# Bank assignment and engine hand-off around the second mixer's output norm, the router counts and the first expert's gather

A Trainium2 kernel in raw Bass, reviewed for correctness before it was run.

## The reference

~~~python
import jax, jax.numpy as jnp
from jax import lax
import numpy as np
D_MODEL = 1024
BATCH = 1
SEQ = 256
DEPTH = 2
GMLP_GROUPS = 8
GMLP_GROUP_DIM = 64
GMLP_WIDTH = GMLP_GROUPS * GMLP_GROUP_DIM
CHUNK = 128
MLA_HEADS = 8
QK_NOPE_DIM = 64
QK_ROPE_DIM = 32
V_HEAD_DIM = 64
Q_LORA_RANK = 384
KV_LORA_RANK = 256
QK_HEAD_DIM = QK_NOPE_DIM + QK_ROPE_DIM
MLA_WIDTH = MLA_HEADS * V_HEAD_DIM
ROPE_THETA = 10000.0
Q_BLOCK = 128
IN_SPLITS = (
    GMLP_WIDTH,
    2 * GMLP_WIDTH,
    2 * GMLP_WIDTH + Q_LORA_RANK,
    2 * GMLP_WIDTH + Q_LORA_RANK + KV_LORA_RANK,
    2 * GMLP_WIDTH + Q_LORA_RANK + KV_LORA_RANK + QK_ROPE_DIM,
    2 * GMLP_WIDTH + Q_LORA_RANK + KV_LORA_RANK + QK_ROPE_DIM + D_MODEL,
)
IN_TOTAL = 2 * GMLP_WIDTH + Q_LORA_RANK + KV_LORA_RANK + QK_ROPE_DIM + 2 * D_MODEL
DENSE_FF = 2752
N_EXPERTS = 8
TOP_K = 2
EXPERT_FF = 3584
MOE_BLOCK = 128
N_DENSE = (DEPTH + 1) // 2
N_MOE = DEPTH // 2
EPS = 1e-6
kernel_name = "hybrid_gmlp_mla_moe_block"
def rms_norm(x, g):
    xf = x.astype(jnp.float32)
    y = xf * lax.rsqrt(jnp.mean(xf * xf, axis=-1, keepdims=True) + EPS)
    return (y * g.astype(jnp.float32)).astype(x.dtype)
def layer_norm(x, g, b):
    xf = x.astype(jnp.float32)
    mu = jnp.mean(xf, axis=-1, keepdims=True)
    xc = xf - mu
    y = xc * lax.rsqrt(jnp.mean(xc * xc, axis=-1, keepdims=True) + EPS)
    return (y * g.astype(jnp.float32) + b.astype(jnp.float32)).astype(x.dtype)
def rope_tables(positions, dtype):
    inv_freq = 1.0 / (ROPE_THETA ** (jnp.arange(0, QK_ROPE_DIM, 2, dtype=jnp.float32) / QK_ROPE_DIM))
    ang = positions.astype(jnp.float32)[..., None] * inv_freq
    return jnp.cos(ang).astype(dtype), jnp.sin(ang).astype(dtype)
def rope(x, cos, sin):
    x1, x2 = jnp.split(x, 2, axis=-1)
    return jnp.concatenate([x1 * cos - x2 * sin, x2 * cos + x1 * sin], axis=-1)
def gmlp_spatial_gating(u, v, ln_g, ln_b, w_s, b_s):
    B, S, _ = u.shape
    u = jax.nn.gelu(u, approximate=False)
    v = layer_norm(jax.nn.gelu(v, approximate=False), ln_g, ln_b)
    vc = v.reshape(B, S // CHUNK, CHUNK, GMLP_GROUPS, GMLP_GROUP_DIM)
    causal = jnp.tril(jnp.ones((CHUNK, CHUNK), dtype=bool))
    ws = jnp.where(causal[None], w_s, jnp.zeros((), w_s.dtype))
    z = jnp.einsum('gts,bcsgd->bctgd', ws, vc) + b_s.T[None, None, :, :, None]
    return u * z.reshape(B, S, GMLP_WIDTH)
def mla_attention(c_q, c_kv, k_rope, cos, sin, q_norm, w_uq, kv_norm, w_ukv):
    B, S, _ = c_q.shape
    q = (rms_norm(c_q, q_norm) @ w_uq).reshape(B, S, MLA_HEADS, QK_HEAD_DIM)
    q_nope, q_pe = jnp.split(q, [QK_NOPE_DIM], axis=-1)
    q_pe = rope(q_pe, cos[:, :, None, :], sin[:, :, None, :])
    kv = (rms_norm(c_kv, kv_norm) @ w_ukv).reshape(B, S, MLA_HEADS, QK_NOPE_DIM + V_HEAD_DIM)
    k_nope, v = jnp.split(kv, [QK_NOPE_DIM], axis=-1)
    k_pe = rope(k_rope, cos, sin)[:, :, None, :]
    q = jnp.concatenate([q_nope, q_pe], axis=-1)
    k = jnp.concatenate([k_nope, jnp.broadcast_to(k_pe, (B, S, MLA_HEADS, QK_ROPE_DIM))], axis=-1)
    scale = QK_HEAD_DIM ** -0.5
    kpos = jnp.arange(S)
    def attend(i):
        q0 = i * Q_BLOCK
        qb = lax.dynamic_slice_in_dim(q, q0, Q_BLOCK, axis=1)
        s = jnp.einsum('bqhd,bkhd->bhqk', qb, k).astype(jnp.float32) * scale
        qpos = q0 + jnp.arange(Q_BLOCK)
        s = jnp.where(kpos[None, :] <= qpos[:, None], s, -jnp.inf)
        p = jax.nn.softmax(s, axis=-1).astype(v.dtype)
        return jnp.einsum('bhqk,bkhd->bqhd', p, v)
    o = lax.map(attend, jnp.arange(S // Q_BLOCK))
    return jnp.moveaxis(o, 0, 1).reshape(B, S, MLA_WIDTH)
def hybrid_mixer(h, cos, sin, w_in, gln_g, gln_b, g_ws, g_bs, q_norm, w_uq, kv_norm, w_ukv,
                 w_branch_a, w_branch_b, w_out):
    proj = h @ w_in
    u, v, c_q, c_kv, k_rope, gate_a, gate_b = jnp.split(proj, IN_SPLITS, axis=-1)
    y_a = gmlp_spatial_gating(u, v, gln_g, gln_b, g_ws, g_bs) @ w_branch_a
    y_b = mla_attention(c_q, c_kv, k_rope, cos, sin, q_norm, w_uq, kv_norm, w_ukv) @ w_branch_b
    merged = jax.nn.sigmoid(gate_a) * y_a + jax.nn.sigmoid(gate_b) * y_b
    return merged @ w_out
def swiglu(h, w_gate, w_up, w_down):
    return (jax.nn.silu(h @ w_gate) * (h @ w_up)) @ w_down
def moe_swiglu(h, w_router, b_router, w1, w3, w2):
    B, S, D = h.shape
    N = B * S
    xt = h.reshape(N, D)
    logits = (xt @ w_router + b_router).astype(jnp.float32)
    top_val, top_idx = lax.top_k(logits, TOP_K)
    gates = jax.nn.softmax(top_val, axis=-1).astype(h.dtype)
    A = N * TOP_K
    flat_e = top_idx.reshape(A).astype(jnp.int32)
    flat_tok = jnp.arange(A, dtype=jnp.int32) // TOP_K
    flat_g = gates.reshape(A)
    order = jnp.argsort(flat_e)
    se, stok, sg = flat_e[order], flat_tok[order], flat_g[order]
    counts = jnp.bincount(flat_e, length=N_EXPERTS).astype(jnp.int32)
    padded = ((counts + MOE_BLOCK - 1) // MOE_BLOCK) * MOE_BLOCK
    start = jnp.cumsum(counts) - counts
    pend = jnp.cumsum(padded)
    pstart = pend - padded
    dest = pstart[se] + (jnp.arange(A, dtype=jnp.int32) - start[se])
    n_blocks = (A + MOE_BLOCK - 1) // MOE_BLOCK + N_EXPERTS
    P = n_blocks * MOE_BLOCK
    buf_tok = jnp.full((P,), N, dtype=jnp.int32).at[dest].set(stok)
    buf_g = jnp.zeros((P,), h.dtype).at[dest].set(sg)
    block_e = jnp.minimum(
        jnp.searchsorted(pend, jnp.arange(n_blocks, dtype=jnp.int32) * MOE_BLOCK, side='right'),
        N_EXPERTS - 1)
    x_pad = jnp.concatenate([xt, jnp.zeros((1, D), h.dtype)], axis=0)
    def run_block(args):
        tok, e = args
        xb = x_pad[tok]
        hb = jax.nn.silu(xb @ w1[e]) * (xb @ w3[e])
        return hb @ w2[e]
    yb = lax.map(run_block, (buf_tok.reshape(n_blocks, MOE_BLOCK), block_e))
    yb = yb.reshape(P, D) * buf_g[:, None]
    out = jnp.zeros((N + 1, D), h.dtype).at[buf_tok].add(yb)[:N]
    return out.reshape(B, S, D)
def setup_inputs(seed: int = 0) -> dict:
    key = jax.random.key(seed)
    ks = iter(jax.random.split(key, 32))
    L, D = DEPTH, D_MODEL
    def nrm(shape, scale):
        return jax.random.normal(next(ks), shape, jnp.float32) * scale
    return {
        "x": nrm((BATCH, SEQ, D), 1.0),
        "c": nrm((BATCH, D), 1.0),
        "positions": jnp.broadcast_to(jnp.arange(SEQ, dtype=jnp.int32)[None, :], (BATCH, SEQ)),
        "ada_w": nrm((L, D, 6 * D), D ** -0.5),
        "ada_b": nrm((L, 6 * D), 0.02),
        "norm_mix_pre": 1.0 + nrm((L, D), 0.05),
        "norm_mix_post": 1.0 + nrm((L, D), 0.05),
        "norm_ffn_pre": 1.0 + nrm((L, D), 0.05),
        "norm_ffn_post": 1.0 + nrm((L, D), 0.05),
        "w_in": nrm((L, D, IN_TOTAL), D ** -0.5),
        "gmlp_ln_g": 1.0 + nrm((L, GMLP_WIDTH), 0.05),
        "gmlp_ln_b": nrm((L, GMLP_WIDTH), 0.02),
        "gmlp_ws": nrm((L, GMLP_GROUPS, CHUNK, CHUNK), CHUNK ** -0.5),
        "gmlp_bs": 1.0 + nrm((L, GMLP_GROUPS, CHUNK), 0.02),
        "mla_q_norm": 1.0 + nrm((L, Q_LORA_RANK), 0.05),
        "mla_w_uq": nrm((L, Q_LORA_RANK, MLA_HEADS * QK_HEAD_DIM), Q_LORA_RANK ** -0.5),
        "mla_kv_norm": 1.0 + nrm((L, KV_LORA_RANK), 0.05),
        "mla_w_ukv": nrm((L, KV_LORA_RANK, MLA_HEADS * (QK_NOPE_DIM + V_HEAD_DIM)), KV_LORA_RANK ** -0.5),
        "w_branch_a": nrm((L, GMLP_WIDTH, D), GMLP_WIDTH ** -0.5),
        "w_branch_b": nrm((L, MLA_WIDTH, D), MLA_WIDTH ** -0.5),
        "w_out": nrm((L, D, D), D ** -0.5),
        "ffn_w_gate": nrm((N_DENSE, D, DENSE_FF), D ** -0.5),
        "ffn_w_up": nrm((N_DENSE, D, DENSE_FF), D ** -0.5),
        "ffn_w_down": nrm((N_DENSE, DENSE_FF, D), DENSE_FF ** -0.5),
        "moe_router": nrm((N_MOE, D, N_EXPERTS), D ** -0.5),
        "moe_router_bias": nrm((N_MOE, N_EXPERTS), 0.01),
        "moe_w1": nrm((N_MOE, N_EXPERTS, D, EXPERT_FF), D ** -0.5),
        "moe_w3": nrm((N_MOE, N_EXPERTS, D, EXPERT_FF), D ** -0.5),
        "moe_w2": nrm((N_MOE, N_EXPERTS, EXPERT_FF, D), EXPERT_FF ** -0.5),
    }
def reference(x, c, positions, ada_w, ada_b, norm_mix_pre, norm_mix_post, norm_ffn_pre, norm_ffn_post,
              w_in, gmlp_ln_g, gmlp_ln_b, gmlp_ws, gmlp_bs, mla_q_norm, mla_w_uq, mla_kv_norm, mla_w_ukv,
              w_branch_a, w_branch_b, w_out, ffn_w_gate, ffn_w_up, ffn_w_down,
              moe_router, moe_router_bias, moe_w1, moe_w3, moe_w2):
    cos, sin = rope_tables(positions, x.dtype)
    c_act = jax.nn.silu(c)
    for l in range(DEPTH):
        mod = (c_act @ ada_w[l] + ada_b[l])[:, None, :]
        sh_m, sc_m, g_m, sh_f, sc_f, g_f = jnp.split(mod, 6, axis=-1)
        h = rms_norm(x, norm_mix_pre[l]) * (1 + sc_m) + sh_m
        y = hybrid_mixer(h, cos, sin, w_in[l], gmlp_ln_g[l], gmlp_ln_b[l], gmlp_ws[l], gmlp_bs[l],
                         mla_q_norm[l], mla_w_uq[l], mla_kv_norm[l], mla_w_ukv[l],
                         w_branch_a[l], w_branch_b[l], w_out[l])
        x = x + g_m * rms_norm(y, norm_mix_post[l])
        h = rms_norm(x, norm_ffn_pre[l]) * (1 + sc_f) + sh_f
        if l % 2 == 0:
            j = l // 2
            y = swiglu(h, ffn_w_gate[j], ffn_w_up[j], ffn_w_down[j])
        else:
            j = l // 2
            y = moe_swiglu(h, moe_router[j], moe_router_bias[j], moe_w1[j], moe_w3[j], moe_w2[j])
        x = x + g_f * rms_norm(y, norm_ffn_post[l])
    return x
_drawn_inputs = setup_inputs
def setup_inputs(seed=0):
    import zlib
    import numpy as np
    out = dict(_drawn_inputs(seed))
    spreads = {}
    factors = {'mla_q_norm': 5.888, 'gmlp_ln_b': 2.67}
    for name, (base, spread) in spreads.items():
        noise = np.random.default_rng([zlib.crc32(name.encode()), seed]).standard_normal(out[name].shape)
        drawn = base * np.exp(spread * noise) if base else spread * noise
        out[name] = __import__('jax').numpy.asarray(drawn.astype(out[name].dtype))
    for name, factor in factors.items():
        out[name] = (out[name] * factor).astype(out[name].dtype)
    return out
~~~

## The kernel before

This version failed with a data race:

~~~text
PsumBankConflict: PSUM bank conflict (core 0): Activation READ(ps) and the earlier DVE READ(ps) both use PSUM bank 3, partitions 0-31, and nothing orders them: the earlier instruction is DVE instruction #523 and engine Activation is only synchronized with DVE instructions through #518. Two engines may not access one 2048-byte PSUM bank within the same 32-partition quadrant at the same time, reads included and whether or not their bytes overlap (here partitions 0-127 on DVE and 0-127 on Activation): the bank is one single-ported RAM per partition and the hardware does not arbitrate. On trn2 the NEFF runs to completion and NRT reports TRAINIUM_NC_ERROR_TYPE_PSUM_COLLISION (NRT_EXEC_COMPLETED_WITH_ERR, code 1004), a colliding read can return corrupted data and a colliding Activation or DVE write is mostly dropped; measured for every pairing of a PE write, an Activation read or write and a DVE read or write in one block, clean across quadrants and across banks. Order the two with a semaphore wait, or put them on different banks. (neuron-cc's scheduler fences such pairs, in a pass concourse does not run; Tile serializes the accesses to each PSUM bank.)
Prior Instruction I-4826 : DVE TensorTensor wait:S[y_full]>=3 out=[dt.float32@r2_set:[[2048, 128], [1, 1024]]] in=[dt.float32@ps_set+1536:[[4096, 128], [1, 1024]], dt.float32@gate_m_set:[[1024, 128], [1, 1024]]] op=AluOpType.mult  update:S[v_step]++1
[cut]
~~~

Parts that the change does not touch are left out, as marked.

~~~python
from contextlib import ExitStack
import numpy as np
import concourse.bass as bass
from concourse import mybir
P = 128
D = 1024
SEQ = 256
T = SEQ // P
K = D // P
L = 2
GROUPS, GDIM = 8, 64
GW = GROUPS * GDIM
HEADS, NOPE, ROPE, VD = 8, 64, 32, 64
QKD = NOPE + ROPE
QR, KVR = 384, 256
QC, KC = QR // P, KVR // P
LATC = QC + KC
HALF = ROPE // 2
THETA = 10000.0
FF_DENSE = 2752
FT = (FF_DENSE + P - 1) // P
FG = FT // 2
LASTROW = (FT * P - FF_DENSE)
EXPERTS = 8
FF_EXP = 3584
GRP = 512
NG = FF_EXP // GRP
SPARE = 3
ITEMS = EXPERTS + SPARE
CH = 2048
NRAW, NSPLIT = 7, 3
PER_ITEM = 6 * NG
EPS = 1e-6
NEG = -1.0e30
FIRST_W = 2
SETUP = 10 + SPARE + HALF
# ... lines 37 to 39 left out
ALU = mybir.AluOpType
ACT = mybir.ActivationFunctionType
AX = mybir.AxisListType.X
SH_M, SC_M, G_M, SH_F, SC_F, G_F = range(6)
COL_C = 0
COL_ADA = COL_C + K
COL_NORM = COL_ADA + L * 6 * K
COL_QN = COL_NORM + L * 2 * K
COL_KVN = COL_QN + L * QC
COL_BS = COL_KVN + L * KC
COL_WR = COL_BS + L * GROUPS
COL_POST = COL_WR + K * EXPERTS
COLS = COL_POST + L * 2 * K
GATE_ORDER = ("ga0", "gb0", "ga1", "ab0", "gb1", "ab1", "ga2", "gb2", "ab2", "ga3", "gb3", "ab3")
UNIT_ORDER = (0, 2, 3, 1, 4, 5)
UNIT_AT = {u: i for i, u in enumerate(UNIT_ORDER)}
# ... lines 56 to 73 left out
WEIGHTS = mixer_chunks(0) + ffn_chunks() + mixer_chunks(1)
CHUNK = {name: s for s, (name, _, _, _) in enumerate(WEIGHTS)}
NW = len(WEIGHTS)
M0, F0, M1 = 0, len(mixer_chunks(0)), len(mixer_chunks(0)) + len(ffn_chunks())
ADA_FIRST = [(0, SH_M), (0, SC_M)]
ADA_AT = [(0, SC_F, M0 + 13), (0, G_M, M0 + 18), (0, SH_F, M0 + 22),
          (1, SH_M, F0), (1, SC_M, F0 + 6), (0, G_F, F0 + 12), (1, G_M, F0 + 21),
          (1, SH_F, M1), (1, SC_F, M1 + 13), (1, G_F, M1 + 18)]
ADA = ADA_FIRST + [(l, v) for l, v, _ in ADA_AT]
# ... lines 83 to 94 left out
STREAM = stream()
RAW_OF = {(kind, n, q): r for r, (kind, n, q) in enumerate(STREAM)}
NR = len(STREAM)
GATES = [(l, v) for l, v in ADA if v in (G_M, G_F)]
# ... lines 99 to 104 left out
def item_order(first):
    out = []
    for g in range(NG):
        out += [(spot(kind, g, h, first), kind, g, h, False) for kind in ("w1", "w3") for h in range(2)]
        if g:
            out += [(spot("w2", g - 1, h), "w2", g - 1, h, False) for h in range(2)]
        elif not first:
            out += [(spot("w2", -1, h), "w2", NG - 1, h, True) for h in range(2)]
    return out
LAST = [(PER_ITEM - 2 + h, "w2", NG - 1, h, False) for h in range(2)]
DRAIN = (7, 0, 1, 2)
Y_BANK = [(3, 5), (3, 5), (3, 5)]
X_BANKS = [(0, 1, 2, 3)] * 4
R_BANK = (0, 5)
RAW_BANK = (1, 3)
QT_BANK, KT_BANK = (1, 2, 3, 4), (5, 6, 0, 1)
S_BANK = {0: 2, 2: 3, 3: 4, 1: 5, 4: 0, 5: 1}
PT_BANK = {0: 2, 2: 3, 3: 4, 1: 5, 4: 4, 5: 5}
BR_BANK = (0, 1, 6, 4)
GATE_BANK = {"ga0": 6, "gb0": 3, "ga1": 3, "gb1": 6, "ga2": 3, "gb2": 6, "ga3": 3, "gb3": 6}
AB_BANK = ((5, 0), (1, 2))
def build(nc, A, out):
    with ExitStack() as ctx:
        def sb(name, shape, dt=f32):
            return ctx.enter_context(nc.sbuf_tensor(name, shape, dt))
        def sem(name):
            return ctx.enter_context(nc.semaphore(name))
        raw = sb("raw", [P, NRAW, CH])
        hi = sb("hi", [P, NSPLIT, CH], f32r)
        lo = sb("lo", [P, NSPLIT, CH], f32r)
        x = sb("x_tok", [P, T, D])
        r2 = sb("r2", [P, T * D])
        r3 = sb("r3", [P, T * D])
        r4 = sb("r4", [P, 4 * 512])
        r5 = sb("r5", [P, T * HEADS * VD])
# ... lines 140 to 147 left out
        AB = sb("scale_shift", [P, 2 * L, 2, K])
# ... lines 149 to 164 left out
        spare_no = sb("spare_no", [P, SPARE, EXPERTS])
        rb = sb("router_bias", [P, EXPERTS])
        eidx = sb("expert_idx", [P, EXPERTS])
        pos_tab, gate_tab = (sb(n, [P, T, ITEMS]) for n in ("pos_tab", "gate_tab"))
        pg = sb("pg", [P, T])
        vals = sb("slot_vals", [P, T, 4])
        held = sb("slot_held", [P, 2, 4])
        dump, ndump = sb("dump_row", [P, 1]), sb("neg_dump_row", [P, 1])
        gidx, sidx = sb("gather_row", [P, 1], i32), sb("scatter_row", [P, 2], i32)
        srow = sb("scatter_row_f", [P, 1])
        rows_x = nc.dram_tensor("rows_x", [SEQ, D], f32, kind="Internal").ap()
        rows_y = nc.dram_tensor("rows_y", [SEQ + P, D], f32, kind="Internal").ap()
        gate_rows = nc.dram_tensor("gate_rows", [len(GATES), K, P], f32, kind="Internal").ap()
        info = sb("info", [P, ITEMS + 1], i32)
        gv = sb("ada_gate", [P, len(GATES), K])
        ps = ctx.enter_context(nc.psum_tensor("ps", [P, 8, 512], f32))
        y_sb = r2[:, :].rearrange("p (t d) -> p t d", t=T)
        v_g = r2[:, 0:T * GW].rearrange("p (t d) -> p t d", t=T)
        u_g = r2[:, T * GW:2 * T * GW].rearrange("p (t d) -> p t d", t=T)
        scratch = r3[:, 0:T * D].rearrange("p (t d) -> p t d", t=T)
        scratch_m = r5[:, :].rearrange("p (c s) -> p c s", c=2)
        hf = r3[:, 0:K * SEQ].rearrange("p (k s) -> p k s", k=K)
        NQ = T * (HEADS + 1) * QKD
        qk = r3[:, 0:NQ].rearrange("p (t h d) -> p t h d", t=T, h=HEADS + 1)
        k_tok = r4[:, 0:T * HEADS * QKD].rearrange("p (t h d) -> p t h d", t=T, h=HEADS)
        pT = r3[:, 0:4 * 512].rearrange("p (u s) -> p u s", u=4)
        lat = r4[:, 0:T * LATC * P].rearrange("p (t d) -> p t d", t=T)
        S = r4[:, :].rearrange("p (u s) -> p u s", u=4)
        v_tok = r5[:, :].rearrange("p (t d) -> p t d", t=T)
        qT = r6[0:QKD, 0:HEADS * SEQ].rearrange("p (h s) -> p h s", h=HEADS)
        kT = r6[0:QKD, HEADS * SEQ:2 * HEADS * SEQ].rearrange("p (h s) -> p h s", h=HEADS)
# ... lines 196 to 235 left out
        pT_full, pT_copied, o_full, o_ready = (sem(n) for n in ("pT_full", "pT_copied", "o_full", "o_ready"))
        brT_full, brTh_ready, brT_ready = sem("brT_full"), sem("brTh_ready"), sem("brT_ready")
        sig_done, mg_done, mth_ready, mt_ready = (sem(n) for n in ("sig_done", "mg_done", "mth_ready", "mt_ready"))
        y_full, x_done, sum_ready = sem("y_full"), sem("x_done"), sem("sum_ready")
        silu_done, hb_done, hbh_ready, hb_ready = (sem(n) for n in ("silu_done", "hb_done", "hbh_ready", "hb_ready"))
        router_full, ex_in, ex_done, sel_ready, count_full, pos_ready, gates_ready, route_ready = (
            sem(n) for n in ("router_full", "ex_in", "ex_done", "sel_ready", "count_full", "pos_ready", "gates_ready",
                             "route_ready"))
        m_pos, m_gath, m_xf, m_xh, m_x = (sem(n) for n in ("m_pos", "m_gath", "m_xf", "m_xh", "m_x"))
        m_gt, m_gtc, m_silu, m_hb, m_t, m_hh, m_h = (sem(n) for n in ("m_gt", "m_gtc", "m_silu", "m_hb", "m_t", "m_hh", "m_h"))
        m_yc, m_sc, m_acc, m_y0 = sem("m_yc"), sem("m_sc"), sem("m_acc"), sem("m_y0")
        xn_ready, xn_out, y_zero = sem("xn_ready"), sem("xn_out"), sem("y_zero")
        first_hot, idx_full, idx_ready = sem("first_hot"), sem("idx_full"), sem("idx_ready")
        xr_full, xr_act, xr_dve = sem("xr_full"), sem("xr_act"), sem("xr_dve")
        bw_ready, bw_full, ov_ready, hot0_ready, m_xa = (sem(n) for n in ("bw_ready", "bw_full", "ov_ready", "hot0_ready", "m_xa"))
        rows_in, rows_out, y_in = sem("rows_in"), sem("rows_out"), sem("y_in")
        o_done, out_done = sem("o_done"), sem("out_done")
        v_step, v_loop, v_rows = sem("v_step"), sem("v_loop"), sem("v_rows")
        p_step = sem("p_step")
        block = ctx.enter_context(nc.Block())
        @block.sync
        def _(sp):
            sp.dma_start(cols[:, :], A["cols"]).then_inc(consts_in, 16)
            sp.dma_start(cbc[:, :], A["c"].to_broadcast([P, D])).then_inc(cbc_in, 16)
            for r, (kind, n, q) in enumerate(STREAM):
                if r >= NRAW:
                    sp.wait_ge(raw_done, r - NRAW + 1)
                if kind == "ada":
                    l, v = ADA[n]
                    src, e = A["w_ada"][l, v, q], CH
                else:
# ... lines 267 to 300 left out
        def _(pool):
            pool.dma_start(pos_i[:, :], A["positions"]).then_inc(small_in, 16)
            pool.dma_start(rb[:, :], A["router_bias"].to_broadcast([P, EXPERTS])).then_inc(small_in, 16)
            def load_ws(l):
                pool.dma_start(r7[:, :], A["ws"][l]).then_inc(ws_in, 16)
            def load_ln(l):
                pool.dma_start(ln_g, A["ln_g"][l:l + 1].to_broadcast([P, GW])).then_inc(ln_in, 16)
                pool.dma_start(ln_b, A["ln_b"][l:l + 1].to_broadcast([P, GW])).then_inc(ln_in, 16)
            def spread_gate(g, dst, s):
                pool.wait_ge(gv_ready, g + 1)
                pool.dma_start(gate_rows[g].rearrange("k p -> p k"), gv[:, g, :],
                               allow_slow_non_contiguous=True).then_inc(gate_out, 16)
                pool.wait_ge(gate_out, 16 * (g + 1))
                pool.dma_start(dst[:, :], gate_rows[g:g + 1].rearrange("o k p -> o (k p)").to_broadcast([P, D])).then_inc(s, 16)
            def mask_ws(l):
                pool.wait_ge(ws_in, 16 * (l + 1))
# ... lines 317 to 319 left out
            pool.memset(ident[:, :], 0.0).then_inc(p_step, 1)
            pool.memset(ones[:, :], 1.0).then_inc(p_step, 1)
            pool.memset(before[:, :], 1.0).then_inc(p_step, 1)
            pool.memset(mask[:, :], 0.0).then_inc(p_step, 1)
            pool.memset(lt_mask[:, :, :], 1.0).then_inc(p_step, 1)
            for j in range(SPARE):
                pool.memset(spare_no[:, j, :], float(j)).then_inc(p_step, 1)
            for f in range(HALF):
                value = float(np.float32(1.0) / np.float32(THETA) ** np.float32(2.0 * f / ROPE))
                pool.memset(inv[:, f:f + 1], value).then_inc(p_step, 1)
            pool.iota(slots_i, pattern=[[1, P]], base=0, channel_multiplier=0).then_inc(p_step, 1)
            pool.iota(eidx_i, pattern=[[1, EXPERTS]], base=0, channel_multiplier=0).then_inc(p_step, 1)
            pool.iota(tok_i, pattern=[[P, T]], base=0, channel_multiplier=1).then_inc(p_step, 1)
            pool.memset(vals[:, :, :], 1.0).then_inc(p_step, 1)
            pool.wait_ge(p_step, SETUP)
# ... lines 335 to 349 left out
            TWO_PI = 2.0 * np.pi
# ... lines 351 to 353 left out
            BIG = 1.5 * 2.0 ** 23
            LIMIT = float(np.nextafter(np.float32(np.pi), np.float32(0)))
# ... lines 356 to 398 left out
            for i in range(EXPERTS):
                if i + 1 < EXPERTS:
# ... lines 401 to 405 left out
                    pool.indirect_dma_start(out=rows_y, out_offset=bass.IndirectOffsetOnAxis(ap=sidx[:, i % 2:i % 2 + 1], axis=0),
                                            in_=r5[:, :], in_offset=None, compute_op=ALU.add).then_inc(rows_out, 16)
            pool.wait_ge(rows_out, 16 * EXPERTS)
            pool.dma_start(y_exp, rows_y[0:SEQ].rearrange("(t p) d -> p t d", p=P)).then_inc(y_in, 16)
        @block.scalar
        def _(act):
# ... lines 412 to 432 left out
            def root(n, at=0):
                roots[0] += 1
                act.wait_ge(var_ready, roots[0])
                act.activation(rstd[:, at:at + n], ms[:, at:at + n], ACT.Sqrt).then_inc(rstd_ready, 1)
            def square(src, t, at):
                act.activation(scratch[:, t, :].rearrange("p (c s) -> p c s", c=2), src, ACT.Square, scale=D ** -0.5,
                               accum_out=ms[:, at:at + 1]).then_inc(sq_done, 1)
            def x_norm():
                for t in range(T):
# ... lines 442 to 473 left out
            def mixer(l):
# ... lines 475 to 493 left out
                for t in range(T):
                    bank = [6, 0][t]
                    act.activation(lat[:, t, QR:QR + KVR], ps[:, bank, 0:KVR], ACT.Copy)
                    act.activation(qk[:, t, HEADS, NOPE:QKD], ps[:, bank, KVR:KVR + ROPE], ACT.Copy).then_inc(lat_copied, 1)
                root(2 * T)
                upto(f"m{l}.v1")
# ... lines 500 to 502 left out
                for kk in range(LATC):
                    act.wait_ge(latT_full, 3 * l + kk // 2 + 1)
                    at = COL_QN + l * QC + kk if kk < QC else COL_KVN + l * KC + kk - QC
                    act.activation(bTh[:, kk, :], ps[:, [5, 6, 0][kk // 2], (kk % 2) * SEQ:(kk % 2 + 1) * SEQ],
                                   ACT.Identity, scale=col(at)).then_inc(latTh_ready, 1)
                upto(f"m{l}.u1", 1)
                root(T)
# ... lines 510 to 588 left out
            def ffn():
                h_hi(1)
                for j in range(FG):
                    upto(f"fu{j}")
                    need(f"fu{j}")
                    for i in (2 * j, 2 * j + 1):
                        if i >= 4:
                            act.wait_ge(hb_ready, i - 3)
                        act.activation(r4[:, (i % 4) * SEQ:(i % 4 + 1) * SEQ], ps[:, i % 3, 0:SEQ], ACT.Silu).then_inc(silu_done, 1)
                    for i in (2 * j, 2 * j + 1):
                        act.wait_ge(hb_done, i + 1)
                        if i >= K:
                            act.wait_ge(used, CHUNK[f"fd{(i - K) // 2}"] + 1)
                        act.activation(bTh[:, i % K, :], r4[:, (i % 4) * SEQ:(i % 4 + 1) * SEQ], ACT.Copy).then_inc(hbh_ready, 1)
                act.activation(warm[:, :], warm[:, :], ACT.Sqrt)
                upto(f"fd{FG - 1}")
                y_norm(1, f"fd{FG - 1}")
                x_norm()
            mixer(0)
            ffn()
            mixer(1)
            def square_m(src, at):
                act.activation(scratch_m, src, ACT.Square, scale=D ** -0.5, accum_out=ms[:, at:at + 1]).then_inc(sq_done, 1)
            def raw_turned(t, half):
                act.wait_ge(xr_full, 2 * t + half + 1)
                act.activation(hf[:, 4 * half:4 * half + 4, t * P:(t + 1) * P],
                               ps[:, RAW_BANK[t] + half, :].rearrange("p (k s) -> p k s", k=4), ACT.Copy).then_inc(xr_act, 1)
            item_hi(0, 0, 1)
            for t in range(T):
                if t:
                    need("m1.wo3")
                else:
                    act.wait_ge(y_full, 3)
                square_m(ps[:, Y_BANK[2][t]:Y_BANK[2][t] + 2, :], t)
                root(1, t)
                if t:
                    for half in range(2):
                        raw_turned(0, half)
                act.wait_ge(x_done, 2 * T + t + 1)
                square_m(x[:, t, :].rearrange("p (c s) -> p c s", c=2), T + t)
                if t:
                    raw_turned(1, 1)
                root(1, T + t)
            for t in range(T):
                m = act.activation(xn[:, t, :], x[:, t, :], ACT.Copy, scale=rstd[:, T + t:T + t + 1])
            m.then_inc(xn_ready, 1)
            item_hi(0, 1, 2)
            act.activation(warm[:, :], warm[:, :], ACT.Exp)
            act.wait_ge(ex_in, 1)
            act.activation(r4[:, 1024:1024 + T * EXPERTS], r4[:, 1024:1024 + T * EXPERTS], ACT.Exp).then_inc(ex_done, 1)
            def first_hi(h):
                act.wait_ge(m_gath, h + 1)
                for kk in (2, 3):
                    k = 4 * h + kk
                    m = act.activation(r3[:, k * P:(k + 1) * P], ps[:, 7 - h, kk * P:(kk + 1) * P], ACT.Identity,
                                       scale=AB[:, 3, 0, k:k + 1], bias=AB[:, 3, 1, k:k + 1])
                m.then_inc(m_xa, 1)
                act.wait_ge(m_xa, h + 1)
                gather_hi(0, 0, h)
            def gather_hi(i, par, h):
                act.wait_ge(m_xf, i * 2 + h + 1)
                act.activation(hTh[:, 4 * h:4 * h + 4, par * P:(par + 1) * P],
                               r3[:, 512 * h:512 * h + 512].rearrange("p (k s) -> p k s", k=4), ACT.Copy).then_inc(m_xh, 1)
            def hidden_hi(i, g):
                act.wait_ge(m_t, i * NG + g + 1)
                act.activation(bTh[:, hslots(g), 0:P], ps[:, 6, :].rearrange("p (c s) -> p c s", c=4), ACT.Copy).then_inc(m_hh, 1)
            def weighted_y(i, par, last):
                act.wait_ge(used, i * PER_ITEM + (NW + last + 1))
                act.wait_ge(rows_out, (i + 1) * 16)
                act.activation(r5[:, :].rearrange("p (c s) -> p c s", c=2), ps[:, 4:6, :], ACT.Identity,
                               scale=held[:, par, 2:3]).then_inc(m_yc, 1)
            def item(i, par, first, ahead):
                if first and ahead:
# ... lines 662 to 671 left out
                for g in range(NG):
# ... lines 673 to 683 left out
                    if g == 3 and not ahead:
                        act.wait_ge(m_gt, i - (EXPERTS - 2))
                        act.activation(r4[:, 512:512 + SEQ], ps[:, 7, 0:SEQ], ACT.Copy).then_inc(m_gtc, 1)
                    if ahead and g >= NG - 2:
                        upto_c(min(c + 3, PER_ITEM - 1))
# ... lines 689 to 702 left out
            def y_half(q):
                act.activation(scratch[:, q // 2, (q % 2) * 512:(q % 2 + 1) * 512], y_exp[:, q // 2, (q % 2) * 512:(q % 2 + 1) * 512],
                               ACT.Square, scale=D ** -0.5, accum_out=ms[:, q:q + 1]).then_inc(sq_done, 1)
            item(0, 0, True, True)
            for i in range(1, EXPERTS - 1):
# ... lines 708 to 728 left out
        def _(dve):
# ... lines 730 to 788 left out
            def root(n):
                link(dve.tensor_scalar(ms[:, 0:n], ms[:, 0:n], EPS, None, ALU.add))
                dve.reciprocal(ms[:, 0:n], ms[:, 0:n]).then_inc(var_ready, 1)
                roots[0] += 1
                dve.wait_ge(rstd_ready, roots[0])
            def mean_square(src, scratch, at, width):
                return dve.scalar_tensor_tensor(scratch, src, 1.0 / width, src, ALU.mult, ALU.mult, accum_out=ms[:, at:at + 1])
# ... lines 796 to 800 left out
            squares = [0]
            def inverse(at):
                squares[0] += 1
                dve.wait_ge(sq_done, squares[0])
                link(dve.tensor_scalar(ms[:, at:at + 1], ms[:, at:at + 1], EPS, None, ALU.add))
                dve.reciprocal(ms[:, at:at + 1], ms[:, at:at + 1]).then_inc(var_ready, 1)
                roots[0] += 1
            def diagonal(t):
                dve.tensor_scalar(diag[:, t, :], ident[:, :], rstd[:, T + t:T + t + 1], None, ALU.mult).then_inc(diag_ready, 1)
            def h_full(n, b):
                dve.wait_ge(xt_full, 4 * n + b + 1)
# ... lines 812 to 825 left out
            def post(n, y, gate, arrived):
                dve.wait_ge(arrived, 16 * (n // 2 + 1))
                for t in range(T):
# ... lines 829 to 831 left out
                    if t:
                        dve.wait_ge(rstd_ready, roots[0])
                        inverse(T)
                        residual(n, t)
                        dve.wait_ge(rstd_ready, roots[0])
                        diagonal(0)
                        inverse(T + 1)
                        dve.wait_ge(rstd_ready, roots[0])
                        diagonal(1)
                    else:
                        dve.wait_ge(rstd_ready, roots[0])
                        residual(n, t)
            def residual(n, t):
                dve.scalar_tensor_tensor(x[:, t, :], y_sb[:, t, :], rstd[:, t:t + 1], x[:, t, :], ALU.mult, ALU.add).then_inc(x_done, 1)
                dve.wait_ge(x_done, T * n + t + 1)
            def in_psum(n):
# ... lines 848 to 855 left out
            dve.wait_ge(pool_setup, 6)
            dve.wait_ge(rstd_ready, roots[0])
            for t in range(T):
                diagonal(t)
# ... lines 860 to 870 left out
            def mixer(l):
# ... lines 872 to 941 left out
                def soft(u):
# ... lines 943 to 951 left out
                    link(dve.reduce_max(mx[:, u, 0:heads], sv, AX))
                    dve.tensor_scalar(nmx[:, u, 0:heads], mx[:, u, 0:heads], -(QKD ** -0.5), None, ALU.mult).then_inc(nmx_ready, 1)
                def scale_o(t):
                    dve.wait_ge(p_ready, 6 * l + (4, 6)[t])
# ... lines 956 to 963 left out
                def branch_lo(i):
# ... lines 965 to 967 left out
                    dve.tensor_tensor(bTl[:, dst[0], dst[1]], ps[:, BR_BANK[i], :].rearrange("p (c s) -> p c s", c=4),
                                      bTh[:, dst[0], dst[1]].bitcast(f32), ALU.subtract).then_inc(brT_ready, 1)
                def merged_lo(h):
                    dve.wait_ge(mth_ready, 2 * l + h + 1)
# ... lines 972 to 1017 left out
            E = EXPERTS
# ... lines 1019 to 1033 left out
            dve.tensor_tensor(wra, wr, AB[:, 3, 0, :].unsqueeze(2).to_broadcast([P, K, E]), ALU.mult)
            dve.reduce_sum(bw, wrb.rearrange("p k e -> p e k"), AX).then_inc(bw_ready, 1)
            item_lo(0, 0, 1)
            def top_two(t):
                dve.wait_ge(router_full, t + 1)
                dve.wait_ge(rstd_ready, roots[0] if t else roots[0] - 2)
                link(dve.scalar_tensor_tensor(lg[:, t, :], ps[:, R_BANK[t], 0:E], rstd[:, T + t:T + t + 1], base, ALU.mult, ALU.add))
                other = lg[:, t, :].unsqueeze(1).to_broadcast([P, E, E])
                own = lg[:, t, :].unsqueeze(2).to_broadcast([P, E, E])
                dve.tensor_tensor(cmp[:, t], other, own, ALU.is_gt)
                link(dve.tensor_tensor(eq[:, t], other, own, ALU.is_equal))
                link(dve.tensor_tensor(eq[:, t], eq[:, t], lt_mask[:, :, :], ALU.mult))
                link(dve.tensor_tensor(cmp[:, t], cmp[:, t], eq[:, t], ALU.add))
                link(dve.reduce_sum(rank[:, t, :], cmp[:, t], AX))
                dve.tensor_scalar(sel[:, t, :], rank[:, t, :], 1.5, None, ALU.is_lt).then_inc(sel_ready, 1)
                dve.wait_ge(sel_ready, t + 1)
            def first_slots(t):
                dve.wait_ge(count_full, t + 1)
                slot = pos_tab[:, t, 0:E]
                link(dve.scalar_tensor_tensor(slot, ps[:, 0, 32 + t * E:32 + (t + 1) * E], 1.0, sel[:, t, :], ALU.add, ALU.mult))
                dve.tensor_scalar(slot, slot, -1.0, None, ALU.add).then_inc(pos_ready, 1)
                dve.wait_ge(pos_ready, t + 1)
                dve.tensor_scalar(r4[:, t * P:(t + 1) * P], slots[:, :], pos_tab[:, t, 0:1], rstd[:, T + t:T + t + 1],
                                  ALU.is_equal, ALU.mult).then_inc(m_pos if t else hot0_ready, 1)
            def mixed(t):
                dve.wait_ge(used, CHUNK["m1.wo3"] + 1) if t else dve.wait_ge(y_full, 3)
                link(dve.tensor_tensor(y_sb[:, t, :].rearrange("p (c s) -> p c s", c=2), ps[:, Y_BANK[2][t]:Y_BANK[2][t] + 2, :],
                                       gate_m[:, :].rearrange("p (c s) -> p c s", c=2), ALU.mult))
                inverse(t)
            dve.wait_ge(gate_m_in, 16 * L)
            mixed(0)
            dve.wait_ge(rstd_ready, roots[0])
            residual(2, 0)
            inverse(T)
            mixed(1)
            dve.wait_ge(bw_full, 1)
            dve.tensor_tensor(base, ps[:, R_BANK[0], 16:16 + E], rb[:, :], ALU.add)
            dve.wait_ge(rstd_ready, roots[0])
            residual(2, 1)
            dve.wait_ge(xr_full, 3)
            dve.tensor_copy(hf[:, 0:4, P:2 * P], ps[:, RAW_BANK[1], :].rearrange("p (k s) -> p k s", k=4)).then_inc(xr_dve, 1)
            inverse(T + 1)
            top_two(0)
            first_slots(0)
            top_two(1)
            first_slots(1)
            link(dve.reduce_max(small[:, 0:T], lg, AX))
            for t in range(T):
                m = dve.tensor_scalar(ex[:, t, :], lg[:, t, :], small[:, t:t + 1], None, ALU.subtract)
            m.then_inc(ex_in, 1)
            dve.wait_ge(count_full, T + 1)
            dve.tensor_scalar(ov, ps[:, 0, 48:48 + E], P + 0.5, None, ALU.is_gt).then_inc(ov_ready, 1)
            dve.wait_ge(ov_ready, 1)
            def gates():
                dve.wait_ge(ex_done, 1)
                link(dve.tensor_tensor(ex, ex, sel, ALU.mult))
                link(dve.reduce_sum(small[:, T:2 * T], ex, AX))
                link(dve.reciprocal(small[:, T:2 * T], small[:, T:2 * T]))
                for t in range(T):
                    m = dve.tensor_scalar(gate_tab[:, t, 0:E], ex[:, t, :], small[:, T + t:T + t + 1], None, ALU.mult)
                m.then_inc(gates_ready, 1)
                dve.wait_ge(gates_ready, 1)
            def spares():
                dve.memset(info_f[:, 0:ITEMS], 0.0)
                link(dve.reduce_sum(info_f[:, ITEMS:ITEMS + 1], ov, AX))
                link(dve.tensor_tensor(ee, lt_mask[:, :, :], ov.unsqueeze(1).to_broadcast([P, E, E]), ALU.mult))
                link(dve.reduce_sum(orank, ee, AX))
                link(dve.tensor_tensor(one, spare_no[:, :, :], orank.unsqueeze(1).to_broadcast([P, SPARE, E]), ALU.is_equal))
# ... lines 1102 to 1121 left out
            def select(i, by_row):
# ... lines 1123 to 1129 left out
                m.then_inc(m_pos, 1)
            def rows(i, par, later=True):
                dve.wait_ge(idx_full, i + 1)
                if later:
# ... lines 1134 to 1138 left out
                dve.wait_ge(v_rows, 2 * i + 2)
                dve.tensor_scalar(sidx[:, par:par + 1], srow[:, :], dump[:, :], None, ALU.add).then_inc(idx_ready, 1)
            def gathered(i, h, first):
                dve.wait_ge(m_gath, i * 2 + h + 1)
# ... lines 1143 to 1158 left out
            def hidden_lo(i, g):
                dve.wait_ge(m_hh, i * NG + g + 1)
                dve.tensor_tensor(bTl[:, hslots(g), 0:P], ps[:, 6, :].rearrange("p (c s) -> p c s", c=4),
                                  bTh[:, hslots(g), 0:P].bitcast(f32), ALU.subtract).then_inc(m_h, 1)
            def add_y(i, q, bank=7):
                ya = y_exp[:, q // 2, (q % 2) * 512:(q % 2 + 1) * 512]
                if q == 0 and isinstance(i, int):
                    dve.wait_ge(y_in, 16)
                elif q == 0:
                    dve.wait_ge(m_acc, (i - (EXPERTS - 1)) * 4)
                dve.wait_ge(m_sc, (i - (EXPERTS - 1)) * 4 + q + 1)
                dve.tensor_tensor(ya, ya, ps[:, bank, :], ALU.add).then_inc(m_acc, 1)
            def item(i, par, first, ahead):
                if first and ahead:
                    for h in range(2):
                        dve.wait_ge(m_gath, h + 1)
                        for kk in (0, 1):
                            k = 4 * h + kk
                            m = dve.tensor_scalar(r3[:, k * P:(k + 1) * P], ps[:, 7 - h, kk * P:(kk + 1) * P],
                                                  AB[:, 3, 0, k:k + 1], AB[:, 3, 1, k:k + 1], ALU.mult, ALU.add)
                        m.then_inc(m_xf, 1)
                    gathered_lo(0, 0, 0)
                    item_lo(0, 1, 2)
                    gathered_lo(0, 0, 1)
                    link(dve.tensor_copy(pg[:, :], pos_tab[:, :, 0]))
                    for t in range(T):
                        m = one_hot(t, 1.0)
                    m.then_inc(first_hot, 1)
                    gates()
                    dve.tensor_copy(vals[:, :, 2], gate_tab[:, :, 0]).then_inc(v_loop, 1)
                    dve.wait_ge(v_loop, 1)
                elif first:
                    dve.wait_ge(m_gt, i - (EXPERTS - 1))
                    select(i, False)
# ... lines 1193 to 1229 left out
            def y_inverse(t):
                squares[0] += 2
                dve.wait_ge(sq_done, squares[0])
                link(dve.scalar_tensor_tensor(ms[:, 2 * t:2 * t + 1], ms[:, 2 * t:2 * t + 1], EPS, ms[:, 2 * t + 1:2 * t + 2],
                                              ALU.add, ALU.add))
                dve.reciprocal(ms[:, t:t + 1], ms[:, 2 * t:2 * t + 1]).then_inc(var_ready, 1)
                roots[0] += 1
            def gated(t):
# ... lines 1238 to 1255 left out
            link(gated(0))
            dve.wait_ge(rstd_ready, roots[0])
            last_residual(1)
            last_residual(0)
            spare = dve.value_load(info[0:1, ITEMS:ITEMS + 1], min_val=0, max_val=SPARE)
            with dve.If(spare > 0):
# ... lines 1262 to 1270 left out
                y_inverse(1)
                dve.wait_ge(rstd_ready, roots[0])
                last_residual(1)
                last_residual(0)
        @block.tensor
        def _(pe):
# ... lines 1277 to 1524 left out
            mixer(1)
            sel = r4[:, 1024 + T * EXPERTS:1024 + 2 * T * EXPERTS].rearrange("p (t e) -> p t e", t=T)
            wra = r4[:, 1024 + 4 * T * EXPERTS:1024 + 4 * T * EXPERTS + K * EXPERTS].rearrange("p (k e) -> p k e", k=K)
            bw = r4[:, 1024 + 4 * T * EXPERTS + K * EXPERTS:1024 + 4 * T * EXPERTS + (K + 1) * EXPERTS]
            def turn_raw(t):
                pe.wait_ge(x_done, 2 * T + t + 1)
                for k in range(K):
                    m = pe.transpose(ps[:, RAW_BANK[t] + k // 4, (k % 4) * P:(k % 4 + 1) * P], x[:, t, k * P:(k + 1) * P], ident[:, :])
                    if k % 4 == 3:
                        m.then_inc(xr_full, 1)
            def route(t, half):
                for k in range(4 * half, 4 * half + 4):
                    m = pe.matmul(ps[:, R_BANK[t], 0:EXPERTS], hf[:, k, t * P:(t + 1) * P], wra[:, k, :],
                                  start=(k == 0), stop=(k == K - 1))
                if half:
                    m.then_inc(router_full, 1)
            def count(dst, tiles):
                for n, (lhs, t) in enumerate(tiles):
                    m = pe.matmul(ps[:, 0, dst:dst + EXPERTS], lhs[:, :], sel[:, t, :], start=(n == 0), stop=(n == len(tiles) - 1))
                m.then_inc(count_full, 1)
            def gather_first(t):
                for k in range(K):
                    m = pe.matmul(ps[:, 7 - k // 4, (k % 4) * P:(k % 4 + 1) * P], x[:, t, k * P:(k + 1) * P], r4[:, t * P:(t + 1) * P],
                                  start=(t == 0), stop=(t == T - 1))
                    if t and k % 4 == 3:
                        m.then_inc(m_gath, 1)
            turn_raw(0)
            pe.wait_ge(bw_ready, 1)
            pe.matmul(ps[:, R_BANK[0], 16:16 + EXPERTS], ones[:, :], bw, start=True, stop=True).then_inc(bw_full, 1)
            pe.wait_ge(xr_act, 1)
            route(0, 0)
            turn_raw(1)
            pe.wait_ge(xr_act, 2)
            route(0, 1)
            pe.wait_ge(xr_dve, 1)
            route(1, 0)
            pe.wait_ge(xr_act, 3)
            route(1, 1)
            pe.wait_ge(sel_ready, 1)
            count(32, [(before, 0)])
            pe.wait_ge(hot0_ready, 1)
            gather_first(0)
            pe.wait_ge(sel_ready, 2)
            count(40, [(ones, 0), (before, 1)])
            count(48, [(ones, 0), (ones, 1)])
            pe.wait_ge(m_pos, 1)
            gather_first(1)
            pe.wait_ge(ov_ready, 1)
            def gather(i, part, bank=7):
                for kk in range(4):
                    k = 4 * part + kk
                    for t in range(T):
                        m = pe.matmul(ps[:, bank, kk * P:(kk + 1) * P], x[:, t, k * P:(k + 1) * P], r4[:, t * P:(t + 1) * P],
                                      start=(t == 0), stop=(t == T - 1))
                m.then_inc(m_gath, 1)
            def slot_rows():
                for t in range(T):
                    m = pe.matmul(ps[:, 7, 0:4], r4[:, t * P:(t + 1) * P], vals[:, t, :], start=(t == 0), stop=(t == T - 1))
                m.then_inc(idx_full, 1)
            def turn_rows(part):
# ... lines 1585 to 1646 left out
            def down(i, g, c0, turn_next=False, last=False):
                pe.wait_ge(m_h, i * NG + g + 1)
                for half in range(2):
# ... lines 1650 to 1664 left out
                    if turn_next and half == 0:
                        turn(i, g + 1)
            def scatter(i, q, bank=7):
                if q and bank == 7:
                    pe.wait_ge(m_acc, (i - (EXPERTS - 1)) * 4 + q)
# ... lines 1670 to 1691 left out
OUT_SHAPE = (1, SEQ, D)
def rows_of(w, kc, tiles=None):
    *lead, k, n = w.shape
    w = w.reshape(*lead, k // (kc * P), kc, P, n)
# ... lines 1696 to 1734 left out
def kernel(**inputs):
# ... lines 1736 to 1739 left out
    for name, a in lay_out({k: np.asarray(v) for k, v in inputs.items()}).items():
        a = np.ascontiguousarray(a)
        arrays[f"in_{name}_dram"] = a
        args[name] = nc.dram_tensor(f"in_{name}_dram", a.shape, mybir.dt.from_np(a.dtype), kind="ExternalInput").ap()
    out = nc.dram_tensor("out_0_dram", OUT_SHAPE, f32, kind="ExternalOutput").ap()
# ... lines 1745 to 1748 left out
~~~

## The change

The change keeps ScalarE, VectorE and TensorE off each other's PSUM banks between the last mixer output and the first expert. The squared sum and the gate multiply of y now work on opposite halves and swap through `ym_done` and `sq_done`, with the two partial sums kept in `msh`. The router bias product moves to bank 7, the total counts move to bank 5, and the first gather is spread over `GATHER_BANK` so that VectorE and ScalarE each evacuate banks of their own.

~~~diff
--- before.py
+++ after.py
@@ -116,8 +116,9 @@
 Y_BANK = [(3, 5), (3, 5), (3, 5)]
 X_BANKS = [(0, 1, 2, 3)] * 4
 R_BANK = (0, 5)
 RAW_BANK = (1, 3)
+GATHER_BANK = (7, 6, 1, 2)
 QT_BANK, KT_BANK = (1, 2, 3, 4), (5, 6, 0, 1)
 S_BANK = {0: 2, 2: 3, 3: 4, 1: 5, 4: 0, 5: 1}
 PT_BANK = {0: 2, 2: 3, 3: 4, 1: 5, 4: 4, 5: 5}
 BR_BANK = (0, 1, 6, 4)
@@ -176,8 +177,9 @@
         rows_y = nc.dram_tensor("rows_y", [SEQ + P, D], f32, kind="Internal").ap()
         gate_rows = nc.dram_tensor("gate_rows", [len(GATES), K, P], f32, kind="Internal").ap()
         info = sb("info", [P, ITEMS + 1], i32)
         gv = sb("ada_gate", [P, len(GATES), K])
+        msh = sb("mean_sq_half", [P, T, 2])
         ps = ctx.enter_context(nc.psum_tensor("ps", [P, 8, 512], f32))
         y_sb = r2[:, :].rearrange("p (t d) -> p t d", t=T)
         v_g = r2[:, 0:T * GW].rearrange("p (t d) -> p t d", t=T)
         u_g = r2[:, T * GW:2 * T * GW].rearrange("p (t d) -> p t d", t=T)
@@ -247,8 +249,9 @@
         xn_ready, xn_out, y_zero = sem("xn_ready"), sem("xn_out"), sem("y_zero")
         first_hot, idx_full, idx_ready = sem("first_hot"), sem("idx_full"), sem("idx_ready")
         xr_full, xr_act, xr_dve = sem("xr_full"), sem("xr_act"), sem("xr_dve")
         bw_ready, bw_full, ov_ready, hot0_ready, m_xa = (sem(n) for n in ("bw_ready", "bw_full", "ov_ready", "hot0_ready", "m_xa"))
+        ym_done = sem("ym_done")
         rows_in, rows_out, y_in = sem("rows_in"), sem("rows_out"), sem("y_in")
         o_done, out_done = sem("o_done"), sem("out_done")
         v_step, v_loop, v_rows = sem("v_step"), sem("v_loop"), sem("v_rows")
         p_step = sem("p_step")
@@ -618,9 +621,13 @@
                 if t:
                     need("m1.wo3")
                 else:
                     act.wait_ge(y_full, 3)
-                square_m(ps[:, Y_BANK[2][t]:Y_BANK[2][t] + 2, :], t)
+                for half in range(2):
+                    if half:
+                        act.wait_ge(ym_done, t + 1)
+                    act.activation(scratch_m[:, half, :], ps[:, Y_BANK[2][t] + half, :], ACT.Square, scale=D ** -0.5,
+                                   accum_out=msh[:, t, half:half + 1]).then_inc(sq_done, 1)
                 root(1, t)
                 if t:
                     for half in range(2):
                         raw_turned(0, half)
@@ -639,9 +646,9 @@
             def first_hi(h):
                 act.wait_ge(m_gath, h + 1)
                 for kk in (2, 3):
                     k = 4 * h + kk
-                    m = act.activation(r3[:, k * P:(k + 1) * P], ps[:, 7 - h, kk * P:(kk + 1) * P], ACT.Identity,
+                    m = act.activation(r3[:, k * P:(k + 1) * P], ps[:, GATHER_BANK[k // 2], (k % 2) * P:(k % 2 + 1) * P], ACT.Identity,
                                        scale=AB[:, 3, 0, k:k + 1], bias=AB[:, 3, 1, k:k + 1])
                 m.then_inc(m_xa, 1)
                 act.wait_ge(m_xa, h + 1)
                 gather_hi(0, 0, h)
@@ -1056,19 +1063,28 @@
                 dve.tensor_scalar(r4[:, t * P:(t + 1) * P], slots[:, :], pos_tab[:, t, 0:1], rstd[:, T + t:T + t + 1],
                                   ALU.is_equal, ALU.mult).then_inc(m_pos if t else hot0_ready, 1)
             def mixed(t):
                 dve.wait_ge(used, CHUNK["m1.wo3"] + 1) if t else dve.wait_ge(y_full, 3)
-                link(dve.tensor_tensor(y_sb[:, t, :].rearrange("p (c s) -> p c s", c=2), ps[:, Y_BANK[2][t]:Y_BANK[2][t] + 2, :],
-                                       gate_m[:, :].rearrange("p (c s) -> p c s", c=2), ALU.mult))
-                inverse(t)
+                for half in (1, 0):
+                    if half == 0:
+                        dve.wait_ge(sq_done, squares[0] + 1)
+                    at = slice(half * 512, (half + 1) * 512)
+                    m = dve.tensor_tensor(y_sb[:, t, at], ps[:, Y_BANK[2][t] + half, :], gate_m[:, at], ALU.mult)
+                    if half:
+                        m.then_inc(ym_done, 1)
+                squares[0] += 2
+                dve.wait_ge(sq_done, squares[0])
+                link(dve.scalar_tensor_tensor(ms[:, t:t + 1], msh[:, t, 0:1], EPS, msh[:, t, 1:2], ALU.add, ALU.add))
+                dve.reciprocal(ms[:, t:t + 1], ms[:, t:t + 1]).then_inc(var_ready, 1)
+                roots[0] += 1
             dve.wait_ge(gate_m_in, 16 * L)
             mixed(0)
             dve.wait_ge(rstd_ready, roots[0])
             residual(2, 0)
             inverse(T)
             mixed(1)
             dve.wait_ge(bw_full, 1)
-            dve.tensor_tensor(base, ps[:, R_BANK[0], 16:16 + E], rb[:, :], ALU.add)
+            dve.tensor_tensor(base, ps[:, 7, 0:E], rb[:, :], ALU.add)
             dve.wait_ge(rstd_ready, roots[0])
             residual(2, 1)
             dve.wait_ge(xr_full, 3)
             dve.tensor_copy(hf[:, 0:4, P:2 * P], ps[:, RAW_BANK[1], :].rearrange("p (k s) -> p k s", k=4)).then_inc(xr_dve, 1)
@@ -1081,9 +1097,9 @@
             for t in range(T):
                 m = dve.tensor_scalar(ex[:, t, :], lg[:, t, :], small[:, t:t + 1], None, ALU.subtract)
             m.then_inc(ex_in, 1)
             dve.wait_ge(count_full, T + 1)
-            dve.tensor_scalar(ov, ps[:, 0, 48:48 + E], P + 0.5, None, ALU.is_gt).then_inc(ov_ready, 1)
+            dve.tensor_scalar(ov, ps[:, R_BANK[1], 32:32 + E], P + 0.5, None, ALU.is_gt).then_inc(ov_ready, 1)
             dve.wait_ge(ov_ready, 1)
             def gates():
                 dve.wait_ge(ex_done, 1)
                 link(dve.tensor_tensor(ex, ex, sel, ALU.mult))
@@ -1173,9 +1189,9 @@
                     for h in range(2):
                         dve.wait_ge(m_gath, h + 1)
                         for kk in (0, 1):
                             k = 4 * h + kk
-                            m = dve.tensor_scalar(r3[:, k * P:(k + 1) * P], ps[:, 7 - h, kk * P:(kk + 1) * P],
+                            m = dve.tensor_scalar(r3[:, k * P:(k + 1) * P], ps[:, GATHER_BANK[k // 2], (k % 2) * P:(k % 2 + 1) * P],
                                                   AB[:, 3, 0, k:k + 1], AB[:, 3, 1, k:k + 1], ALU.mult, ALU.add)
                         m.then_inc(m_xf, 1)
                     gathered_lo(0, 0, 0)
                     item_lo(0, 1, 2)
@@ -1537,21 +1553,21 @@
                     m = pe.matmul(ps[:, R_BANK[t], 0:EXPERTS], hf[:, k, t * P:(t + 1) * P], wra[:, k, :],
                                   start=(k == 0), stop=(k == K - 1))
                 if half:
                     m.then_inc(router_full, 1)
-            def count(dst, tiles):
+            def count(bank, dst, tiles):
                 for n, (lhs, t) in enumerate(tiles):
-                    m = pe.matmul(ps[:, 0, dst:dst + EXPERTS], lhs[:, :], sel[:, t, :], start=(n == 0), stop=(n == len(tiles) - 1))
+                    m = pe.matmul(ps[:, bank, dst:dst + EXPERTS], lhs[:, :], sel[:, t, :], start=(n == 0), stop=(n == len(tiles) - 1))
                 m.then_inc(count_full, 1)
             def gather_first(t):
                 for k in range(K):
-                    m = pe.matmul(ps[:, 7 - k // 4, (k % 4) * P:(k % 4 + 1) * P], x[:, t, k * P:(k + 1) * P], r4[:, t * P:(t + 1) * P],
+                    m = pe.matmul(ps[:, GATHER_BANK[k // 2], (k % 2) * P:(k % 2 + 1) * P], x[:, t, k * P:(k + 1) * P], r4[:, t * P:(t + 1) * P],
                                   start=(t == 0), stop=(t == T - 1))
                     if t and k % 4 == 3:
                         m.then_inc(m_gath, 1)
             turn_raw(0)
             pe.wait_ge(bw_ready, 1)
-            pe.matmul(ps[:, R_BANK[0], 16:16 + EXPERTS], ones[:, :], bw, start=True, stop=True).then_inc(bw_full, 1)
+            pe.matmul(ps[:, 7, 0:EXPERTS], ones[:, :], bw, start=True, stop=True).then_inc(bw_full, 1)
             pe.wait_ge(xr_act, 1)
             route(0, 0)
             turn_raw(1)
             pe.wait_ge(xr_act, 2)
@@ -1560,14 +1576,14 @@
             route(1, 0)
             pe.wait_ge(xr_act, 3)
             route(1, 1)
             pe.wait_ge(sel_ready, 1)
-            count(32, [(before, 0)])
+            count(0, 32, [(before, 0)])
             pe.wait_ge(hot0_ready, 1)
             gather_first(0)
             pe.wait_ge(sel_ready, 2)
-            count(40, [(ones, 0), (before, 1)])
-            count(48, [(ones, 0), (ones, 1)])
+            count(0, 40, [(ones, 0), (before, 1)])
+            count(R_BANK[1], 32, [(ones, 0), (ones, 1)])
             pe.wait_ge(m_pos, 1)
             gather_first(1)
             pe.wait_ge(ov_ready, 1)
             def gather(i, part, bank=7):
~~~

## The check

The check is the build for the chip, then a run in the instruction-level simulator with its race detector on. The run must end, and the outputs must be finite and agree with the reference within bounds. The ways it can end:

A. it passes
B. a data race: two accesses to the same memory (SBUF, PSUM or DRAM) that nothing orders, a PSUM bank conflict among them
C. a semaphore race: a wait that different increments can meet, or an increment or clear that is not ordered with a wait and can change what the wait sees
D. deadlock or hang: instructions wait on each other for ever, whether the build finds the cycle, the simulator stops, or the run times out
E. NaN or inf turns up in an output or on the way
F. wrong values: finite, but they differ from the reference by more than the check allows
G. a read of memory that was never written or still holds another tile's data, or an access out of bounds
H. the build refuses the kernel: no space, an operand or instruction that the hardware rules do not allow, or a check of the builder such as low-precision accumulation
I. the chip stops the program with an error

## The review, before the run

**Y halves (the reported conflict).** For t=0, ScalarE reads bank 3 while VectorE reads bank 4.
- ScalarE reaches bank 4 only after `act.wait_ge(ym_done, t + 1)`. VectorE reaches bank 3 only after `dve.wait_ge(sq_done, squares[0] + 1)`.
- For t=1 the same holds on banks 5 and 6.
- Each first half is independent of the swap, so there is no cycle.
- ScalarE adds two to `sq_done` and VectorE adds two to `squares[0]`. `var_ready` and `roots[0]` still advance once per root, in the order y0, x0, y1, x1 on both engines.
- `msh` is read after the second `sq_done`. The half-0 multiply has no increment, but the following `link(...)` waits on a later VectorE instruction before `residual` reads `y_sb`.
- Shapes are [P,512] throughout. The sum `(msh0 + EPS) + msh1` is right.

**Router banks.**
- The bias product goes to bank 7 and is read by `base`. PE rewrites bank 7 only after `hot0_ready`, which VectorE posts later. Safe.
- `route(0,*)` writes bank 0 while VectorE reads bank 7. Safe.
- `turn_raw(1)` writes banks 3 and 4 after `x_done` reaches 6, past both engines' y reads. Safe.
- `route(1,*)` in bank 5 follows the same wait. `top_two(0)` reads bank 0, and PE returns there only after `sel_ready`.
- `count(R_BANK[1], 32, ...)` writes bank 5 after `sel_ready` 2, while `first_slots(1)` reads bank 0. Safe. `count_full` reaches 3, as `T + 1` asks.
- `xr_full` runs 1 to 4 and `xr_act` 1 to 3, matching their waits.

**Gather evacuation.** VectorE reads banks 7 and 1, ScalarE reads 6 and 2. `m_gath` 1 comes at k=3, when banks 7 and 6 are finished and PE moves to 1 and 2. The indices agree on all three engines. The first item's expert matmuls are not shown. If one wrote bank 2 after only the first half of the gathered input, it would meet ScalarE's second read. That risk remains open.

**Gather accumulation: least trust.** `gather_first(t)` walks all eight k for t=0, and only later walks all eight for t=1, with `start=(t == 0), stop=(t == T - 1)`. Two k share each bank, so two accumulation groups are open in one bank across the same four quadrants.

The Trainium skill's PSUM page says that a starting matmul clears the written bits of the whole 2 KiB bank in every quadrant it touches, while leaving the data. Worked through for bank 7:
1. t=0, k=0, start: columns 0:128 are written and their bits set.
2. t=0, k=1, start: all of the bank's bits are cleared, columns 128:256 are written, and only their bits are set.
3. t=1, k=0, no start: the bits of columns 0:128 are clear, so the product overwrites the tile-0 partial sum.
4. t=1, k=1, no start: the bits are set, so it accumulates correctly.

The same happens in banks 6, 1 and 2, so k=0, 2, 4 and 6 lose the tile-0 contribution. A slot of expert 0 whose token lies in the first 128 gets zero there, and `AB[:, 3, 1, k]` turns that into shift alone. Half of its 1024 input features are wrong.

With 512 assignments over 8 experts, about 64 fall on expert 0, roughly 32 of them from tile 0. On a chip those output rows will be finite and clearly off. No ordering rule is broken, so the race detector has nothing to report.

The later `gather(i, part)` is correct because it nests t inside kk and closes each group before the next start. `gather_first` needs that order, or, as far as the written bits go, a start only on each bank's first matmul of the t=0 pass.

**Numerics elsewhere.** Nothing new reads unwritten memory, and empty slots stay finite.

Chances: A 8%, B 15%, C 2%, D 3%, E 1%, F 63%, G 3%, H 4%, I 1%.

Forecast: F

## The result

The version failed with a data race.

~~~text
RaceCondition: Single-core race (core 0)
READ(rstd) without proper synchronization with prior op WRITE(rstd) which is Activation instruction #322, but this READ is only synchronized with Activation instructions through #320.
Prior Instruction I-2190 : ACT Activation wait:S[var_ready]>=18 out=[dt.float32@rstd_set+3:[[4, 128], [1, 1]]] in=[dt.float32@mean_sq_set+3:[[4, 128], [1, 1]], 0, 1, 0] func=ActivationFunctionType.Sqrt  update:S[rstd_ready]++1
Current Instruction I-2192 : ACT Activation out=[dt.float32@r6_set+3072:[[4096, 128], [1, 1024]]] in=[dt.float32@x_tok_set+1024:[[2048, 128], [1, 1024]], 0, dt.float32@rstd_set+3:[[4, 128], [1, 1]], 0] func=ActivationFunctionType.Copy  update:S[xn_ready]++1
~~~

## The repair

A later version passed the same check. Against the failing version:

~~~diff
--- before.py
+++ after.py
@@ -630,20 +630,21 @@
                 root(1, t)
                 if t:
                     for half in range(2):
                         raw_turned(0, half)
                 act.wait_ge(x_done, 2 * T + t + 1)
                 square_m(x[:, t, :].rearrange("p (c s) -> p c s", c=2), T + t)
                 if t:
                     raw_turned(1, 1)
                 root(1, T + t)
+            act.wait_ge(rstd_ready, roots[0])
             for t in range(T):
-                m = act.activation(xn[:, t, :], x[:, t, :], ACT.Copy, scale=rstd[:, T + t:T + t + 1])
+                m = act.activation(xn[:, t, :], x[:, t, :], ACT.Identity, scale=rstd[:, T + t:T + t + 1])
             m.then_inc(xn_ready, 1)
             item_hi(0, 1, 2)
             act.activation(warm[:, :], warm[:, :], ACT.Exp)
             act.wait_ge(ex_in, 1)
             act.activation(r4[:, 1024:1024 + T * EXPERTS], r4[:, 1024:1024 + T * EXPERTS], ACT.Exp).then_inc(ex_done, 1)
             def first_hi(h):
                 act.wait_ge(m_gath, h + 1)
                 for kk in (2, 3):
                     k = 4 * h + kk
@@ -1555,19 +1556,19 @@
                 if half:
                     m.then_inc(router_full, 1)
             def count(bank, dst, tiles):
                 for n, (lhs, t) in enumerate(tiles):
                     m = pe.matmul(ps[:, bank, dst:dst + EXPERTS], lhs[:, :], sel[:, t, :], start=(n == 0), stop=(n == len(tiles) - 1))
                 m.then_inc(count_full, 1)
             def gather_first(t):
                 for k in range(K):
                     m = pe.matmul(ps[:, GATHER_BANK[k // 2], (k % 2) * P:(k % 2 + 1) * P], x[:, t, k * P:(k + 1) * P], r4[:, t * P:(t + 1) * P],
-                                  start=(t == 0), stop=(t == T - 1))
+                                  start=(t == 0 and k % 2 == 0), stop=(t == T - 1 and k % 2 == 1))
                     if t and k % 4 == 3:
                         m.then_inc(m_gath, 1)
             turn_raw(0)
             pe.wait_ge(bw_ready, 1)
             pe.matmul(ps[:, 7, 0:EXPERTS], ones[:, :], bw, start=True, stop=True).then_inc(bw_full, 1)
             pe.wait_ge(xr_act, 1)
             route(0, 0)
             turn_raw(1)
             pe.wait_ge(xr_act, 2)
~~~

## Which parts matter

Each of these was run through the same check:

- only the part of the repair at lines 1564 to 1564 (from `start=(t == 0), stop=(t == T - 1))`) of the failing version: failed with a data race, as before

## Why

**The fault.** ScalarE reads its own result with no wait. The last statement of its t loop is `root(1, T + t)`, which issues `act.activation(rstd[:, at:at + n], ms[:, at:at + n], ACT.Sqrt).then_inc(rstd_ready, 1)`. Straight after the loop come the scaled copies, `m = act.activation(xn[:, t, :], x[:, t, :], ACT.Copy, scale=rstd[:, T + t:T + t + 1])`. Nothing between them waits on `rstd_ready`.

**Matching the message.** T is 2.
- The prior write goes to `rstd_set+3`, column T + 1, so it is `root(1, T + 1)` of the t=1 pass.
- The current read takes `x_tok_set+1024`, which is `x[:, 1, :]`, with `rstd_set+3` as scale. It is the t=1 copy, and its line shows no wait.

**Why "only through #320".** With the Sqrt as #322, counting ScalarE's printed activations backwards puts `raw_turned(1, 1)` at #321 and the t=1 `square_m` of x at #320. This assumes each activation takes one number. VectorE's `inverse(T + 1)` waits on `sq_done`, which covers that square, and then posts `var_ready`. The Sqrt waits on `var_ready`. So ScalarE knows its own stream to have finished through #320, and nothing tells it about #321 or #322.

**Why the t=0 copy is not reported.** It reads column 2. Before `residual(2, 1)` VectorE waits for the roots of y0, x0 and y1. That residual raises `x_done`, on which ScalarE waits in the t=1 pass.

**Not introduced by the change.** The copies and the root before them stand unchanged in the older version. That run stopped earlier, at a conflict on bank 3, which belongs to the t=0 pass of the same loop. Once that pair was ordered, the run reached the copies.

**What removes it.** The line is `act.wait_ge(rstd_ready, roots[0])`, placed before the copies. ScalarE's `roots[0]` counts the roots it has issued, and each raises `rstd_ready` by one, so the wait passes only when the last Sqrt has completed. This is a real ordering, not a silencing. No run had this line alone.

**What does not.** The new start and stop conditions in `gather_first` were run alone, and the race stayed. They address a separate matter. By the rule for starting matmuls, the old loop's second start in a bank clears the bits of the first group, whose t=1 matmul then overwrites its t=0 partial sum. With a start only on the even k of t=0, the odd k finds clear bits and overwrites, and t=1 accumulates in both. That a kernel with only the wait added would give wrong values on a chip is likely from the code, but not run.

`ACT.Copy` became `ACT.Identity` in the copies. This adds no ordering and `rstd` is still the scale, so it cannot explain the end of the race. Whether Copy with a per-partition scale would have given a wrong value, and whether the version needs Identity to pass, is not settled by any run shown.

## On a chip

It could do harm: the Trainium skill's page "VectorE: DVE Perf Modes" reports, measured on trn2, that a ScalarE accumulator output used as the next op's `scale` operand with no semaphore is read stale. Here the writer is a Sqrt output rather than an accumulator output and the t=0 copy lies between, and the page says one intervening op (measured for VectorE) removes the staleness. So the chip might often give the right value, and nothing shown settles it.

## The review in hindsight

The sentence "No ordering rule is broken, so the race detector has nothing to report." speaks of the accumulation in `gather_first` and holds there. What went wrong is an omission: a forecast of F also needed the other accesses to be ordered, and the reads of `rstd` were not checked. The review counted `var_ready` and `roots[0]` in order but never listed who reads `rstd`. One reader is ScalarE itself, in the copies right after `root(1, T + t)`, and those lines are printed in full.

The code showed the need. `first_hi` has ScalarE wait on its own `m_xa` before `gather_hi` reads what it wrote, and in the printed code VectorE has waited on `rstd_ready` before it uses `rstd`. The copies had no such wait. The earlier run had also stopped before these copies, so it had cleared nothing after that point.

The accumulation argument about `gather_first` stands on the written-bit rule, and the repair does what the review proposed: a start only on each bank's first matmul. A race earlier in the run comes first, though. The 15% for B named no place that raced.

## What to carry to other kernels

When a fix removes the first race a run reported, treat everything after that point as unchecked, including lines the fix leaves alone. For each small per-partition operand such as `rstd`, list every reader, the engine that wrote it among them, and ask for a completion wait: program order on one engine was not enough here. Keep apart the faults that a run would stop on and those that only the final comparison sees, since the first kind hides the second.
